# Transformer layer: two SwiGLU FFNs, attention and gated recurrence, PLE, final norm

A Trainium2 kernel in Tile, and a series of changes to it. Each change is traced through the code, then its result is given.

Most activations stay feature-major as `[P, T]` tiles of the 38-slot `blk` pool, and every weight in `plan` is streamed by DMA through three `wraw` slots and split into float32r hi and lo parts in seven `w` slots. `ensure` walks the list of weight items in a fixed order, one or four preparation steps per item, and runs ahead of the matmuls that take the parts. The first two gate and up column blocks of each FFN go through `product8`; the other twenty go through `product7`, which forms them with seven half-size products. Small jobs wait in `side`, which counts down once per contraction step, and many PSUM evacuations wait in `deferred` until `flush`. ScalarE and VectorE are wrapped in `InOrder` and keep program order; the scheduler orders all other work by data dependencies and free slots.

## The inputs

The reference program's inputs, by name, type and shape:

~~~text
x: float32 [1, 1024, 1024]
p: float32 [1, 1, 1024, 256]
rel_bias: float32 [32, 8]
lb_param: float32 [2, 512]
norm_ffn1: float32 [1, 1024]
w_ffn1_in: float32 [1, 1024, 5632]
w_ffn1_out: float32 [1, 2816, 1024]
norm_mix: float32 [1, 1024]
w_in: float32 [1, 1024, 4864]
attn_sinks: float32 [1, 8]
rec_norm: float32 [1, 128]
w_att_proj: float32 [1, 512, 1024]
w_rec_proj: float32 [1, 512, 1024]
w_out: float32 [1, 1024, 1024]
norm_ffn2: float32 [1, 1024]
w_ffn2_in: float32 [1, 1024, 5632]
w_ffn2_out: float32 [1, 2816, 1024]
norm_ple: float32 [1, 1024]
w_ple_gate: float32 [1, 1024, 1024]
w_ple_proj: float32 [1, 256, 1024]
norm_final: float32 [1024]
~~~

## The kernel

This version passes the check below. Parts that the changes do not touch are left out, as marked.

~~~python
from contextlib import ExitStack
import concourse.bass as bass
import concourse.tile as tile
from concourse import bass_utils, mybir
from concourse._compat import with_exitstack
F32 = mybir.dt.float32
F32R = mybir.dt.float32r
I32 = mybir.dt.int32
AF = mybir.ActivationFunctionType
ALU = mybir.AluOpType
AX = mybir.AxisListType
P = 128
T = 1024
HB = 512
D = 1024
DC = D // P
DFF = 2816
FC = DFF // P
PLE = 256
EPS = 1e-6
NEG = -1e30
ATT_SCALE = 64 ** -0.5
C_AQ, C_AK, C_AV, C_RQ, C_RF, C_RI, C_RG, C_GA, C_GB = 0, 512, 640, 768, 1280, 1792, 2304, 2816, 3840
NB = T // P
HALVES = (slice(0, HB), slice(HB, T))
R_FFN1, R_MIX, R_FFN2, R_PLE, R_FINAL, R_LB0, R_LB1, R_REC = 0, 8, 16, 24, 32, 40, 44, 48
N_ROWS = 49
class InOrder:
    def __init__(self, tc, engine):
        self.tc, self.engine = tc, engine
    def __getattr__(self, name):
        method = getattr(self.engine, name)
        def call(*args, **kwargs):
            return self.tc.keep_in_program_order(method(*args, **kwargs))
        return call
class Engines:
    def __init__(self, tc):
        self.tensor, self.sync, self.gpsimd = tc.nc.tensor, tc.nc.sync, tc.nc.gpsimd
        self.scalar, self.vector = InOrder(tc, tc.nc.scalar), InOrder(tc, tc.nc.vector)
@with_exitstack
def kernel_body(ctx: ExitStack, tc: tile.TileContext, x, p, rel_bias, lb_param, norm_ffn1, w_ffn1_in,
                      w_ffn1_out, norm_mix, w_in, attn_sinks, rec_norm, w_att_proj, w_rec_proj, w_out,
                      norm_ffn2, w_ffn2_in, w_ffn2_out, norm_ple, w_ple_gate, w_ple_proj, norm_final,
                      c_ident, c_onehot, c_negrow, c_levels, out):
    nc = Engines(tc)
    const = ctx.enter_context(tc.tile_pool(name="const", bufs=1))
    blk_pool = ctx.enter_context(tc.tile_pool(name="blk", bufs=38))
    stage = ctx.enter_context(tc.tile_pool(name="stage", bufs=3))
    wpool = ctx.enter_context(tc.tile_pool(name="wpool", bufs=7))
    scr_pool = ctx.enter_context(tc.tile_pool(name="scr", bufs=5))
    small = ctx.enter_context(tc.tile_pool(name="small", bufs=3))
    psum = ctx.enter_context(tc.tile_pool(name="psum", bufs=8, space=bass.MemoryType.PSUM))
    dram = ctx.enter_context(tc.tile_pool(name="dram", bufs=1, space=bass.MemoryType.DRAM))
    def blk(dt=F32, name="blk"):
        return blk_pool.tile([P, T], dt, name=name, tag="blk")
    def scr(name="scr"):
        return scr_pool.tile([P, HB], F32, name=name, tag="scr")
    def bank():
        return psum.tile([P, HB], F32, name="ps", tag="ps")
    def f32(t):
        return t.bitcast(F32)
    ident = const.tile([P, P], F32, name="ident")
    nc.sync.dma_start(ident, c_ident)
    levels = const.tile([P, 320], I32, name="levels")
    warm = const.tile([P, 1], F32, name="warm")
    nc.vector.memset(warm, 0.0)
    nc.scalar.activation(warm, warm, AF.Silu)
    def split(src, dt_hi, dt_lo, hi_eng=None, lo_eng=None):
        (hi_eng or nc.scalar.copy)(dt_hi, src)
        (lo_eng or nc.vector).tensor_sub(dt_lo, src, f32(dt_hi))
    GROUPS = (6, 6, 5, 5)
    PAIRED = (0, 4, 1, 5, 2, 6, 3, 7)
    PLAIN = 2
    def cols(w, c, n=P, k0=0, kc=DC):
        return w[k0 * P:(k0 + kc) * P, c:c + n].rearrange("(k p) c -> p k c", p=P)
    def load_cols(*a, **kw):
        return lambda raw: nc.sync.dma_start(raw.rearrange("p (k c) -> p k c", c=P), cols(*a, **kw))
    def load_aq(i):
        def load(raw):
            rv = raw.rearrange("p (k j c) -> p k j c", j=2, c=64)
            for j in range(2):
                nc.sync.dma_start(rv[:, :, j, :], cols(w_in[0], C_AQ + (4 * j + i) * 64, 64))
        return load
    def load_att_proj(c):
        def load(raw):
            for j in range(2):
                nc.sync.dma_start(
                    raw[64 * j:64 * j + 64, :].rearrange("p (k c) -> p k c", c=P),
                    w_att_proj[0, 256 * j:256 * j + 256, c * P:(c + 1) * P].rearrange("(k p) c -> p k c", p=64))
        return load
    def plan_ffn(n, w_up, w_down):
        f0 = 0
        for f in range(FC):
            yield f"gate{n}.{f}", DC, load_cols(w_up, f * P)
            yield f"up{n}.{f}", DC, load_cols(w_up, DFF + f * P)
        for gn in GROUPS:
            for c in range(DC):
                yield f"down{n}.{f0}.{c}", gn, load_cols(w_down, c * P, P, f0, gn)
            f0 += gn
    HEAD = (("ri", C_RI), ("rf", C_RF), ("rq", C_RQ), ("rg", C_RG))
    GATES = [f"g{n}{c}" for c in range(DC) for n in "ab"]
    MIX = ["av", "ak", "aq0", "aq1", *GATES[0:3], "aq2", *GATES[3:6], "aq3"]
    MIX += [f"{n}{hh}" for hh in range(4) for n, _ in HEAD] + GATES[6:]
    def plan_mix():
        c0 = {f"{n}{hh}": c + hh * P for hh in range(4) for n, c in HEAD}
        c0.update({f"g{n}{c}": (C_GA, C_GB)["ab".index(n)] + c * P for c in range(DC) for n in "ab"})
        c0.update({"av": C_AV, "ak": C_AK})
        for key in MIX:
            yield key, DC, load_aq(int(key[2])) if key[:2] == "aq" else load_cols(w_in[0], c0[key])
        for c in range(DC):
            yield f"pa{c}", 4, load_att_proj(c)
            yield f"pb{c}", 4, load_cols(w_rec_proj[0], c * P, P, 0, 4)
        for c in PAIRED:
            yield f"out{c}", DC, load_cols(w_out[0], c * P)
    def plan_ple():
        for r in range(2):
            for c in range(DC):
                yield f"ple{r}.{c}", DC, load_cols(w_ple_gate[0], c * P)
    plan = [*plan_ffn(1, w_ffn1_in[0], w_ffn1_out[0]), *plan_mix(), *plan_ffn(2, w_ffn2_in[0], w_ffn2_out[0]),
            *plan_ple()]
    raws, items, where = [], [], {}
    def plain(key):
        return int(key.split(".")[1]) < PLAIN
    for r, (key, _, _) in enumerate(plan):
        if key[:2] != "up" or plain(key):
            where[key] = len(items)
            items.append((r, key[:4] == "gate" and not plain(key)))
    prepared = [{} for _ in items]
    done = [0, 0]
    def load_to(r):
        while len(raws) < min(r, len(plan)):
            i = len(raws)
            raw = stage.tile([P, plan[i][1] * P], F32, name="wraw", tag="wraw")
            plan[i][2](raw)
            raws.append(raw)
    def parts(src, n, lo_eng=None):
        hi = wpool.tile([P, n], F32R, name="whi", tag="w")
        lo = wpool.tile([P, n], F32R, name="wlo", tag="w")
        split(src, hi, lo, lo_eng=lo_eng)
        return [(hi[:, i:i + HB], lo[:, i:i + HB]) for i in range(0, n, HB)] if n == T else (hi, lo)
    def columns_step(i, r):
        load_to(r + 3)
        n = plan[r][1] * P
        hi = wpool.tile([P, n], F32R, name="whi", tag="w")
        lo = wpool.tile([P, n], F32R, name="wlo", tag="w")
        split(raws[r], hi, lo, lo_eng=nc.gpsimd if plan[r][0][:3] == "ple" else None)
        raws[r] = None
        prepared[i]["w"] = hi, lo
    def halves_step(i, r, step):
        w = prepared[i]
        if step == 1:
            load_to(r + 3)
# ... lines 153 to 159 left out
        elif step == 3:
            s = blk(name="wsum")
            nc.vector.tensor_sub(s[:, 0:HB], raws[r][:, 0:HB], raws[r + 1][:, 0:HB])
            nc.vector.tensor_sub(s[:, HB:T], raws[r][:, HB:T], w.pop("s")[:, HB:T])
            w["S3"], w["S4"] = parts(s, T)
            raws[r] = None
            load_to(r + 4)
        else:
            t = wpool.tile([P, T], F32R, name="whl", tag="w")
            split(raws[r + 1][:, HB:T], t[:, 0:HB], t[:, HB:T])
            w["A22"] = t[:, 0:HB], t[:, HB:T]
            raws[r + 1] = None
            load_to(r + 5)
    def ensure(i, step=1):
        while done < [min(i, len(items) - 1), step] and done[0] < len(items):
            k, n = done
            r, halves = items[k]
            if n == (4 if halves else 1):
                if k == len(items) - 1:
                    return
                done[:] = [k + 1, 0]
                continue
            if halves:
                halves_step(k, r, n + 1)
            else:
                columns_step(k, r)
            done[1] = n + 1
    deferred = []
    def flush():
        while deferred:
            deferred.pop(0)()
    def weights(key):
        i = where[key]
        ensure(i)
        ensure(i + 1)
        flush()
        return prepared[i].pop("w")
    def passes(w, k, xs):
        wh = w[0][:, k * P:(k + 1) * P]
        wl = w[1][:, k * P:(k + 1) * P]
        return (wh, xs[k][0]), (wh, xs[k][1]), (wl, xs[k][0])
    side = []
    def side_step():
        if side:
            side[0][0] -= 1
            if side[0][0] == 0:
                side.pop(0)[1]()
    def gemm_steps(w, kc, xs, ps):
        for k in range(kc):
            for n, (wk, xk) in enumerate(passes(w, k, xs)):
                for b in range(2):
                    nc.tensor.matmul(ps[b], wk, xk[:, HALVES[b]], start=(k == 0 and n == 0),
                                     stop=(k == kc - 1 and n == 2))
            side_step()
            yield
    def product7(key, right, post, before={}):
        i = where[key]
        w = prepared[i]
        def step(n):
            for f in before.get(n, ()):
                f()
        def prod(ps, left, rt, first=True):
            wh, wl = w.pop(left)
            for k in range(4):
                xh, xl = right[k][rt]
                ks = slice(k * P, (k + 1) * P)
                for n, (a, b) in enumerate(((wh, xh), (wh, xl), (wl, xh))):
                    nc.tensor.matmul(ps, a[:, ks], b, start=first and k + n == 0, stop=k == 3 and n == 2,
                                     skip_group_check=not first)
                side_step()
        ensure(i, 2)
        step(1)
        a = bank()
        prod(a, "A11", "B11")
        flush()
        ensure(i, 3)
        step(2)
        b = bank()
# ... lines 238 to 244 left out
        nc.vector.tensor_add(u2, b, p1)
        ensure(i, 4)
        step(4)
        prod(a, "A12", "B21", first=False)
        u4 = scr("u4")
        nc.vector.tensor_add(u4, e, u2)
        ensure(i + 1, 1)
        step(5)
        g = bank()
# ... lines 254 to 258 left out
        post.c22(g, u4)
        ensure(i + 1, 2)
        step(7)
        prod(g, "A22", "T4", first=False)
        post.c12(f, u4)
        deferred.append(lambda: post.c21(g, u2))
    class Halves:
        def __init__(self):
            self.x, self.t = {}, {}
        def put(self, k, hi, lo):
            if k:
                h, l = blk(F32R, "xh"), blk(F32R, "xl")
                ts = [(h[:, sl], l[:, sl]) for sl in HALVES]
            else:
                ts = [(t[:, HALVES[0]], t[:, HALVES[1]]) for t in (blk(F32R, "xhl"), blk(F32R, "xhl2"))]
            for b, sl in enumerate(HALVES):
                hi(sl, ts[b][0])
            for b, sl in enumerate(HALVES):
                lo(sl, ts[b][1], f32(ts[b][0]))
                self.t[f"B{k + 1}{b + 1}"] = ts[b]
        def put_x(self, k):
            x = self.x[k]
            self.put(k, lambda sl, hi: nc.scalar.copy(hi, x[:, sl]),
                     lambda sl, lo, hi: nc.vector.tensor_sub(lo, x[:, sl], hi))
        def parts(self, src, a, b):
            hi, lo = blk(F32R, "xh"), blk(F32R, "xl")
            split(src, hi, lo)
            self.t[a], self.t[b] = [(hi[:, sl], lo[:, sl]) for sl in HALVES]
        def sums(self):
            be, bo = self.x.pop(0), self.x.pop(1)
            self.t13, self.t24 = t13, t24 = blk(name="xsum"), blk(name="xsum")
            nc.vector.tensor_sub(t13[:, 0:HB], be[:, HB:T], be[:, 0:HB])
            nc.vector.tensor_sub(t13[:, HB:T], bo[:, HB:T], be[:, HB:T])
            nc.vector.tensor_add(t24[:, 0:HB], t13[:, HB:T], be[:, 0:HB])
            nc.vector.tensor_sub(t24[:, HB:T], bo[:, 0:HB], t24[:, 0:HB])
        def p24(self):
            self.parts(self.t24, "T2", "T4")
            del self.t24
        def p13(self):
            self.parts(self.t13, "T1", "T3")
            del self.t13
        def all(self):
            self.sums()
            self.p24()
            self.p13()
        def __getitem__(self, n):
            return self.t[n]
    def product8(n, f, xt, order, before={}):
        def step(i):
            for a in before.get(i, ()):
                a()
        if f == 0:
            ensure(where[f"up{n}.{f}"])
        ws_ = [weights(f"gate{n}.{f}"), None]
        pg, pu = [bank(), bank()], [bank(), bank()]
        for i, c in enumerate(order):
            step(i)
            xs = [xt[c % 4][f"B{c // 4 + 1}{b + 1}"] for b in range(2)]
            for j, ps in enumerate((pg, pu)):
                if ws_[j] is None:
                    ws_[j] = weights(f"up{n}.{f}")
                wh, wl = (w[:, c * P:(c + 1) * P] for w in ws_[j])
                for m, (w, part) in enumerate(((wh, 0), (wh, 1), (wl, 0))):
                    for b in range(2):
                        nc.tensor.matmul(ps[b], w, xs[b][part], start=i == 0 and m == 0, stop=i == DC - 1 and m == 2)
                side_step()
        step(DC)
        return pg, pu
    def gemm(key, kc, xs):
        w = weights(key)
        ps = [bank(), bank()]
        for _ in gemm_steps(w, kc, xs, ps):
            pass
        return ps
    def sums(acc, nt=NB):
        v = small.tile([P, nt], F32, name="st_v", tag="st_v")
        for t0 in range(0, nt, 4):
            n = min(4, nt - t0)
            ps = bank()
            for t in range(n):
                nc.tensor.transpose(ps[:, t * P:(t + 1) * P], acc[:, (t0 + t) * P:(t0 + t + 1) * P], ident)
            nc.vector.tensor_reduce(v[:, t0:t0 + n], ps[:, 0:n * P].rearrange("p (t q) -> p t q", q=P), AX.X,
                                    ALU.add)
        return v
    def rsqrt_steps(v, n_feat, nt=NB):
        nc.vector.tensor_scalar(v, v, 1.0 / n_feat, EPS, ALU.mult, ALU.add)
        bits = small.tile([P, nt], I32, name="st_b", tag="st_b")
        nc.vector.tensor_scalar(bits, v.bitcast(I32), -0.5, 1597463007.0, ALU.mult, ALU.add)
        r = bits.bitcast(F32)
        nc.vector.tensor_scalar_mul(v, v, -0.5)
        for _ in range(3):
            yield
            r2 = small.tile([P, nt], F32, name="st_r2", tag="st_r2")
            nc.vector.tensor_mul(r2, r, r)
            nc.vector.tensor_mul(r2, r2, v)
            rn = small.tile([P, nt], F32, name="st_r", tag="st_r")
            nc.vector.scalar_tensor_tensor(rn, r2, 1.5, r, ALU.add, ALU.mult)
            r = rn
        return r
    def rsqrt(v, n_feat, nt=NB):
        steps = rsqrt_steps(v, n_feat, nt)
        while True:
            try:
                next(steps)
            except StopIteration as e:
                return e.value
    def stats(acc, n_feat, nt=NB):
        return rsqrt(sums(acc, nt), n_feat, nt)
    def bcast(r, name):
        rb = blk(name=name)
        for b in range(2):
            ps = bank()
            for t in range(4):
                nc.tensor.transpose(ps[:, t * P:(t + 1) * P], r[:, 4 * b + t:4 * b + t + 1].to_broadcast([P, P]),
                                    ident)
            nc.scalar.copy(rb[:, HALVES[b]], ps)
        return rb
    R = {}
    def stats_later(acc, first_at=5, then=3):
        def first():
            R["r"] = stats(acc, D)
        def second():
            R["rstd"] = bcast(R["r"], "rstd")
        R.pop("rstd", None)
        side.extend([[first_at, first], [then, second]])
    def add_square(acc, h, c):
        if c == 0:
            nc.scalar.activation(acc, h, AF.Square)
        else:
            for b, sl in enumerate(HALVES):
                sq = scr("sq")
                nc.scalar.activation(sq, h[:, sl], AF.Square)
                (nc.vector if b and c == DC - 1 else nc.gpsimd).tensor_add(acc[:, sl], acc[:, sl], sq)
    def prep(h, gcol, name):
        hi = blk(F32R, name + "h")
        lo = blk(F32R, name + "l")
        for sl in HALVES:
            nc.scalar.activation(hi[:, sl], h[:, sl], AF.Copy, scale=gcol)
        for sl in HALVES:
            nc.vector.scalar_tensor_tensor(lo[:, sl], h[:, sl], gcol, f32(hi)[:, sl], ALU.mult, ALU.subtract)
        return hi, lo
    rows = const.tile([64, P], F32, name="rows")
    nc.sync.dma_start(rows[R_FFN1:R_FFN1 + DC, :], norm_ffn1.rearrange("o (c q) -> (o c) q", q=P))
    xcol = {}
    for i, c in enumerate(PAIRED):
        xcol[c] = blk(name="xcol")
        nc.sync.dma_start(xcol[c].rearrange("p (t q) -> p t q", q=P),
                          x[0, :, c * P:(c + 1) * P].rearrange("(t p) q -> p t q", p=P))
        if i == 1:
            load_to(2)
    for r0, src in ((R_MIX, norm_mix), (R_FFN2, norm_ffn2), (R_PLE, norm_ple)):
        nc.sync.dma_start(rows[r0:r0 + DC, :], src.rearrange("o (c q) -> (o c) q", q=P))
    nc.sync.dma_start(rows[R_FINAL:R_FINAL + DC, :], norm_final.rearrange("(c q) -> c q", q=P))
    nc.sync.dma_start(rows[R_LB0:R_LB0 + 8, :], lb_param.rearrange("l (c q) -> (l c) q", q=P))
    nc.sync.dma_start(rows[R_REC:R_REC + 1, :], rec_norm)
    nc.sync.dma_start(levels, c_levels)
    rel_t = const.tile([32, 8], F32, name="rel_t")
    nc.sync.dma_start(rel_t, rel_bias)
    onehot = blk(name="onehot")
    nc.sync.dma_start(onehot[0:32, 0:384], c_onehot)
    nc.sync.dma_start(onehot[0:8, 384:768], c_negrow)
    sinks = const.tile([P, 8], F32, name="sinks")
    nc.sync.dma_start(sinks, attn_sinks.to_broadcast([P, 8]))
    pcol = const.tile([P, N_ROWS], F32, name="pcol")
    def gain(r, c):
        return pcol[:, r + c:r + c + 1]
    ps = bank()
    nc.tensor.transpose(ps[:, 0:DC], rows[0:DC, :], ident[0:DC, 0:DC])
    nc.vector.tensor_copy(pcol[:, 0:DC], ps[:, 0:DC])
    hspill = dram.tile([DC, P, T], F32, name="hspill")
    aspill = dram.tile([2, FC, P, T], F32, name="aspill")
    xv = const.tile([P, NB], F32, name="xv")
    xt = [Halves() for _ in range(4)]
    def take_x(c):
        h = blk(name="hT")
        pair, k = xt[c % 4], c // 4
        ps = [bank(), bank()]
        src = xcol.pop(c)
        for b in range(2):
            for t in range(4):
                nc.tensor.transpose(ps[b][:, t * P:(t + 1) * P], src[:, (4 * b + t) * P:(4 * b + t + 1) * P], ident)
        g = gain(R_FFN1, c)
        pair.put(k, lambda sl, hi: nc.scalar.activation(hi, ps[sl.start // HB], AF.Copy, scale=g),
                 lambda sl, lo, hi: nc.vector.scalar_tensor_tensor(lo, ps[sl.start // HB], g, hi, ALU.mult,
                                                                   ALU.subtract))
        for b, sl in enumerate(HALVES):
            nc.scalar.copy(h[:, sl], ps[b])
        pair.x[k] = blk(name="xe")
        nc.vector.tensor_scalar_mul(pair.x[k], h, g)
        nc.sync.dma_start(hspill[c], h)
    xrow = {}
    def load_rows(ts):
        for t in ts:
            xrow[t] = blk(name="xrow")
            nc.sync.dma_start(xrow[t], x[0, t * P:(t + 1) * P, :])
    def squares(ts):
        for t in ts:
            r = xrow.pop(t)
            nc.scalar.activation(r, r, AF.Square, accum_out=xv[:, t:t + 1])
    def first_rstd():
        R["rstd"] = bcast(rsqrt(xv, D), "rstd")
    def first_units(xt):
        us = [Gated(1, f) for f in range(2)]
        take_x(0)
        take_x(4)
        before = {i: [lambda c=PAIRED[i + 1]: take_x(c)] for i in range(1, 7)}
        before[4].append(xt[0].sums)
        before[5].append(xt[0].p24)
        before[6].append(xt[0].p13)
        us[0].keep(*product8(1, 0, xt, PAIRED, before))
        us[1].keep(*product8(1, 1, xt, PAIRED, {
            0: [xt[1].sums, xt[1].p24], 1: [xt[1].p13], 2: [xt[2].sums, xt[2].p24], 4: [xt[2].p13],
            5: [xt[3].sums, xt[3].p24], 7: [lambda: ensure(where["gate1.2"], 2)]}))
        return {
            2: {1: [lambda: load_rows((0, 1))], 2: [xt[3].p13, lambda: load_rows((2, 3)), lambda: squares((0, 1))],
                3: [lambda: load_rows((4, 5)), lambda: squares((2, 3))],
                4: [lambda: load_rows((6, 7)), lambda: squares((4, 5))], 5: [lambda: squares((6, 7)), first_rstd]},
            3: {4: [us[0].rest], 6: [us[1].rest]}}
    def small_params():
        ps = bank()
        nc.tensor.transpose(ps[:, 0:N_ROWS], rows[0:N_ROWS, :], ident[0:N_ROWS, 0:N_ROWS])
        nc.vector.tensor_copy(pcol[:, DC:], ps[:, DC:N_ROWS])
    lb = const.tile([P, 4], F32, name="lb")
    lb1 = const.tile([P, 4], F32, name="lb1")
    reld = dram.tile([8, P * 384], F32, name="reld")
    def parameters():
        small_params()
        ps = bank()
        nc.tensor.matmul(ps[0:8, 0:384], rel_t, onehot[0:32, 0:384], start=True, stop=True)
        relrow = small.tile([8, 384], F32, name="relrow", bufs=1)
        nc.vector.tensor_add(relrow, ps[0:8, 0:384], onehot[0:8, 384:768])
        nc.sync.dma_start(reld.rearrange("h (r k) -> h r k", k=384),
                            relrow.rearrange("h (o k) -> h o k", o=1).to_broadcast([8, P, 384]))
        lbm = small.tile([P, 4], F32, name="lbm", bufs=1)
        nc.vector.tensor_max(lbm, pcol[:, R_LB0:R_LB0 + 4], pcol[:, R_LB1:R_LB1 + 4])
        lbe = small.tile([P, 2, 4], F32, name="lbe", bufs=1)
        for j, r in enumerate((R_LB0, R_LB1)):
            nc.vector.tensor_sub(lbe[:, j, :], pcol[:, r:r + 4], lbm)
        nc.scalar.activation(lbe, lbe, AF.Exp)
        lbs = small.tile([P, 4], F32, name="lbs", bufs=1)
        nc.vector.tensor_add(lbs, lbe[:, 0, :], lbe[:, 1, :])
        nc.vector.reciprocal(lbs, lbs)
        nc.vector.tensor_mul(lb, lbe[:, 0, :], lbs)
        nc.vector.tensor_scalar(lb1, lb, -1.0, 1.0, ALU.mult, ALU.add)
    side.append([40, parameters])
    class Gated:
        def __init__(self, n, f):
            self.n, self.f = n, f
            self.g, self.u = blk(name="a"), blk(name="u")
        def silu(self, sl):
            nc.scalar.activation(self.g[:, sl], self.g[:, sl], AF.Silu)
        def keep(self, pg, pu):
            for b, sl in enumerate(HALVES):
                nc.scalar.copy(self.g[:, sl], pg[b])
            for b, sl in enumerate(HALVES):
                nc.scalar.copy(self.u[:, sl], pu[b])
        def rest(self):
            nc.vector.tensor_mul(self.g, self.g, R["rstd"])
            nc.scalar.activation(self.g, self.g, AF.Silu)
            self.out()
        def all(self, pg, pu):
            for b, sl in enumerate(HALVES):
                nc.vector.tensor_mul(self.g[:, sl], pg[b], R["rstd"][:, sl])
                self.silu(sl)
            for b, sl in enumerate(HALVES):
                nc.vector.tensor_copy(self.u[:, sl], pu[b])
            self.out()
        def out(self):
            nc.gpsimd.tensor_mul(self.u, self.u, R["rstd"])
            nc.gpsimd.tensor_mul(self.g, self.g, self.u)
            nc.sync.dma_start(aspill[self.n - 1, self.f], self.g)
        def c11(self, a):
            sl = HALVES[0]
            nc.vector.tensor_mul(self.g[:, sl], a, R["rstd"][:, sl])
            self.silu(sl)
        def c22(self, g, u4):
            nc.vector.tensor_add(self.u[:, HALVES[1]], g, u4)
        def c12(self, f, u4):
            sl = HALVES[1]
            nc.vector.tensor_add(self.g[:, sl], f, u4)
            nc.vector.tensor_mul(self.g[:, sl], self.g[:, sl], R["rstd"][:, sl])
            self.silu(sl)
        def c21(self, g, u2):
            nc.vector.tensor_add(self.u[:, HALVES[0]], g, u2)
            self.out()
    def swiglu(n, xt, next_row, after, first):
        araw, gs = {}, {}
        def fetch(f):
            araw[f] = blk(name="araw")
            nc.sync.dma_start(araw[f], aspill[n - 1, f])
        def part(f):
            gs[f] = split_blk(araw.pop(f), "g")
        last = {3: [lambda: fetch(0), lambda: fetch(1)], 6: [lambda: part(0), lambda: fetch(2), lambda: fetch(3)],
                7: [lambda: part(1), lambda: fetch(4)]}
        before = {**first(xt), FC - 1: last}
        for f in range(PLAIN, FC):
            product7(f"gate{n}.{f}", xt, Gated(n, f), before.get(f, {}))
        hT = []
        nxt = []
# ... lines 558 to 561 left out
        for c in range(DC):
            h = blk(name="hT")
            nc.sync.dma_start(h, hspill[c])
            hT.append(h)
        f0 = 0
        for gi, gn in enumerate(GROUPS):
            final = gi == len(GROUPS) - 1
            def down(c, ps, final=final):
                for b, sl in enumerate(HALVES):
                    nc.vector.scalar_tensor_tensor(hT[c][:, sl], ps[b], 0.5, hT[c][:, sl], ALU.mult, ALU.add)
                if final:
                    nxt.append(prep(hT[c], gain(next_row, c), "xg"))
                    add_square(acc, hT[c], c)
                    after(c, hT[c])
# ... lines 576 to 578 left out
            for c in range(DC):
                if not final and c == 0:
                    fetch(f1)
                ps = gemm(f"down{n}.{f0}.{c}", gn, [gs[f] for f in range(f0, f1)])
                deferred.append(lambda c=c, ps=ps, down=down: down(c, ps))
                if not final and c < GROUPS[gi + 1]:
                    if c + 1 < GROUPS[gi + 1]:
                        fetch(f1 + c + 1)
# ... lines 587 to 591 left out
    def split_blk(src, name):
        hi, lo = blk(F32R, name + "h"), blk(F32R, name + "l")
        for sl in HALVES:
            split(src[:, sl], hi[:, sl], lo[:, sl])
        return hi, lo
    def spill(c, h):
        nc.sync.dma_start(hspill[c], h)
    _, xg, acc = swiglu(1, xt, R_MIX, spill, first_units)
    stats_later(acc)
    tasks = {}
    queue = []
    def proj_task(key):
        w = weights(key)
        ps = [bank(), bank()]
        yield from gemm_steps(w, DC, xg, ps)
        deferred.append(lambda: projected(key, ps))
    def projected(key, ps):
        if key in GATES:
            j, c = "ab".index(key[1]), int(key[2:])
            for b, sl in enumerate(HALVES):
                o = scr("gl")
                nc.vector.tensor_mul(o, ps[b], R["rstd"][:, sl])
                nc.sync.dma_start(gspill[j, c, :, sl], o)
        elif key[:2] in ("aq", "ak"):
            o = [[blk(F32R, key) for _ in range(1 if key[1] == "q" else 2)] for _ in range(2)]
            for b, sl in enumerate(HALVES):
                t = scr("qk")
                nc.vector.tensor_mul(t, ps[b], R["rstd"][:, sl])
                for j in range(2):
                    (stack_q if key[1] == "q" else stack_k)(t, o[j], j, sl)
            tasks[key] = o
        else:
            o = blk(name=key)
            for b, sl in enumerate(HALVES):
                nc.vector.tensor_mul(o[:, sl], ps[b], R["rstd"][:, sl])
            tasks[key] = o
    def rows_of(j):
        return slice(64 * j, 64 * j + 64), slice(64 - 64 * j, 128 - 64 * j)
    def stack_q(t, o, j, sl):
        own, other = rows_of(j)
        nc.scalar.copy(o[0][own, sl], t[own, :])
        nc.vector.tensor_sub(o[0][other, sl], t[own, :], f32(o[0])[own, sl])
    def stack_k(t, o, j, sl):
        own, other = rows_of(j)
        nc.scalar.copy(o[0][own, sl], t[own, :])
        nc.scalar.copy(o[0][other, sl], t[own, :])
        nc.vector.tensor_sub(o[1][own, sl], t[own, :], f32(o[0])[own, sl])
        nc.vector.tensor_sub(o[1][other, sl], t[own, :], f32(o[0])[own, sl])
    def pump(n):
        while n and queue:
            try:
                next(queue[0])
                n -= 1
            except StopIteration:
                queue.pop(0)
    def need(name):
        while name not in tasks:
            if not queue:
                flush()
            pump(1)
        return tasks.pop(name)
    def to_tok(src, name):
        o = blk(name=name)
        for b in range(2):
            ps = bank()
            for t in range(4):
                c = 4 * b + t
                nc.tensor.transpose(ps[:, t * P:(t + 1) * P], src[:, c * P:(c + 1) * P], ident)
            nc.scalar.copy(o[:, HALVES[b]], ps)
        return o
    gspill = dram.tile([2, DC, P, T], F32, name="gspill")
    queue += [proj_task(key) for key in MIX]
    bias = [blk(name="bias") for _ in range(2)]
    for j in range(2):
        src = bass.AP(reld.tensor, reld.offset + j * 4 * P * 384 + 127, [[383, P], [P * 384, 4], [1, 256]])
        nc.sync.dma_start(bias[j].rearrange("p (h k) -> p h k", k=256), src)
    avT = need("av")
# ... lines 669 to 672 left out
    def attention(i, u, q, dst):
# ... lines 674 to 676 left out
        for j in range(2):
# ... lines 678 to 693 left out
            else:
                nc.vector.scalar_tensor_tensor(
                    sv[:, j], pv, ATT_SCALE, bj.rearrange("p (o k) -> p o k", o=1).to_broadcast([P, 2, 256]),
                    ALU.mult, ALU.add)
        sink = sinks[:, i:i + 5:4].rearrange("p (j o) -> p j o", o=1).to_broadcast([P, 2, 2])
        m4 = small.tile([P, 2, 2], F32, name="m4", tag="m4")
        nc.vector.tensor_reduce(m4, sv, AX.X, ALU.max)
        nc.vector.tensor_max(m4, m4, sink)
        d4 = small.tile([P, 2, 2], F32, name="d4", tag="d4")
        nc.vector.tensor_sub(d4, sink, m4)
        nm4 = small.tile([P, 2, 2], F32, name="nm4", tag="nm4")
        nc.vector.tensor_scalar_mul(nm4, m4, -1.0)
        den = small.tile([P, 2, 2], F32, name="den", tag="den")
# ... lines 707 to 713 left out
        nc.vector.tensor_tensor(
            out=s.rearrange("p (a k) -> p a k", k=256), in0=s.rearrange("p (a k) -> p a k", k=256),
            in1=den.rearrange("p j (n o) -> p (j n) o", o=1).to_broadcast([P, 4, 256]), op=ALU.mult)
        yield
        sts = []
        for j in range(2):
            pt = bank()
            for a in range(4):
                if n0 == 0 and a == 0:
                    continue
                nc.tensor.transpose(pt[:, a * P:(a + 1) * P], s[:, (4 * j + a) * P:(4 * j + a + 1) * P], ident)
            a0 = P if n0 == 0 else 0
            st = scr("pT")
            nc.scalar.copy(st[:, a0:], pt[:, a0:])
            sts.append(st)
        yield
        po = bank()
# ... lines 731 to 743 left out
    for step in range(16 + 2):
        if step < 16:
            i, u = divmod(step, 4)
            if u == 0:
                q = aq.pop(0) if i == 0 else need(f"aq{i}")
                o = blk(name="att")
                outs.append(o)
            units.append(attention(i, u, q, o))
            next(units[step])
            pump(2)
# ... lines 754 to 756 left out
        if step >= 2:
            next(units[step - 2], None)
            pump(2)
    def hgrn(hh):
# ... lines 761 to 774 left out
        for b in range(2):
# ... lines 776 to 779 left out
            nc.vector.tensor_tensor(
                out=at[:, HALVES[b]].rearrange("p (c t) -> p c t", t=P), in0=ps.rearrange("p (c t) -> p c t", t=P),
                in1=ident.rearrange("p (o t) -> p o t", o=1).to_broadcast([P, 4, P]), op=ALU.mult)
        def upper(x, b):
            return x.rearrange("p (n x b) -> p n x b", x=2, b=b)[:, :, 1, :]
        def fold(x, b, side, factor):
            n = T // b // 2
            v = x.rearrange("p (n x b) -> p n x b", x=2, b=b)[:, :, side, :]
            w = factor[:, 0:2 * n].rearrange("p (n x) -> p n x", x=2)[:, :, 1 - side:2 - side]
            (nc.gpsimd if side else nc.vector).tensor_tensor(out=v, in0=v, in1=w.to_broadcast([P, n, b]), op=ALU.mult)
        def double(factor, n):
            fn = decays[:, T - 2 * n:T - n]
            v = factor[:, 0:2 * n].rearrange("p (n x) -> p n x", x=2)
            nc.vector.tensor_tensor(out=fn.rearrange("p (n x) -> p n x", x=1), in0=v[:, :, 0:1],
                                    in1=v[:, :, 1:2], op=ALU.mult)
            return fn
        def folds(*bs):
            for b in bs:
                fold(k, b, 0, F[b])
        def place(ps_, level, sub, j, c0, nc_, b):
            rows_ = slice(64 * j, 64 * j + 64) if sub else slice(0, P)
            width = 64 if sub else P
            dst = at[rows_, c0 * P:(c0 + nc_) * P].rearrange("p (c t) -> p c t", t=P)
            dst = dst[:, :, width * j:width * j + width].rearrange("p c (n x b) -> p c n x b", x=2, b=b)[:, :, :, 1, :]
            n = width // b // 2
            m0, m1 = level
            nc.vector.copy_predicated(
                dst, levels[rows_, m0:m1].rearrange("p (o n b) -> p o n b", o=1, b=b)
                .to_broadcast([64 if sub else P, nc_, n, b]),
                ps_.rearrange("p c (n b) -> p c n b", b=b))
        decays = blk(name="decays")
# ... lines 811 to 813 left out
        F = {1: f}
# ... lines 815 to 824 left out
        def two_levels(b):
            tiles = [blk(name="q48") for _ in range(2)]
            F[2 * b] = double(F[b], T // b // 2)
            def part(i, g):
                return tiles[i][:, 0:768].rearrange("p (s g u) -> p s g u", g=3, u=32)[:, :, g, :]
# ... lines 830 to 834 left out
            for i, sl in enumerate(HALVES):
                u = upper(q[:, sl], 2 * b).rearrange("p (s n) b -> p s n b", s=8)
                nc.scalar.copy(part(i, 1).rearrange("p s (n b) -> p s n b", b=2 * b), u)
                nc.gpsimd.tensor_tensor(
                    out=part(i, 2).rearrange("p s (n b) -> p s n b", b=2 * b), in0=u,
                    in1=near[:, 8 * i:8 * i + 8].to_broadcast([P, 8, 16 // b, 2 * b]), op=ALU.mult)
            fold(q, 2 * b, 1, F[2 * b])
            F[4 * b] = double(F[2 * b], T // b // 4)
# ... lines 843 to 845 left out
        for b in range(2):
            ps = bank()
            for t in range(4):
                c = 4 * b + t
                nc.tensor.matmul(ps[:, t * P:(t + 1) * P], k[:, c * P:(c + 1) * P], q12[:, c * P:(c + 1) * P],
                                 start=True, stop=True)
            pvs.append(ps.rearrange("p (c g u) -> p c g u", g=2, u=64))
        folds(2)
        for b, pv in enumerate(pvs):
# ... lines 855 to 891 left out
        S = blk(name="S")
# ... lines 893 to 932 left out
    def load_gates(c):
        g = [blk(name="gate") for _ in range(2)]
        for j in range(2):
            nc.sync.dma_start(g[j], gspill[j, c])
        return g
# ... lines 938 to 962 left out
    def residual(c, h, ps):
        for b, sl in enumerate(HALVES):
            nc.vector.tensor_add(h[:, sl], ps[b], h[:, sl])
        pair, k = xt[c % 4], c // 4
        e = pair.x[k] = blk(name="xe")
        nc.scalar.activation(e, h, AF.Copy, scale=gain(R_FFN2, c))
        add_square(acc, h, PAIRED.index(c))
        nc.sync.dma_start(hspill[c], h)
        if c != 6:
            pair.put_x(k)
# ... lines 973 to 978 left out
    side.extend([[1, lambda: R.update(r=stats(acc, D))], [4, lambda: R.update(rstd=bcast(R["r"], "rstd"))]])
    def second_units(xt):
        order = (0, 4, 1, 5, 2, 3, 7, 6)
        us = [Gated(2, f) for f in range(2)]
        ps = product8(2, 0, xt, order, {
            0: [lambda: xt[2].put_x(1)], 2: [xt[0].sums, xt[0].p24], 4: [xt[0].p13], 5: [xt[1].sums], 7: [xt[1].p24]})
        us[0].all(*ps)
        ps = product8(2, 1, xt, order, {
            0: [xt[1].p13], 1: [xt[2].sums, xt[2].p24], 2: [xt[2].p13], 3: [xt[3].sums, xt[3].p24],
            5: [xt[3].p13], 7: [lambda: ensure(where["gate2.2"], 2)]})
        us[1].all(*ps)
        return {}
# ... lines 991 to 1013 left out
    def product(w, kc, xs, sl):
        ps = bank()[:, 0:sl.stop - sl.start]
        for k in range(kc):
            for n, (wk, xk) in enumerate(passes(w, k, xs)):
                nc.tensor.matmul(ps, wk, xk[:, sl], start=(k == 0 and n == 0), stop=(k == kc - 1 and n == 2))
            side_step()
        return ps
    def turn(c, t0, n, hg):
        ps = bank()
        for t in range(n):
            nc.tensor.transpose(ps[:, t * P:(t + 1) * P], hg[:, t * P:(t + 1) * P], ident)
        for t in range(n):
            (nc.scalar.copy if t % 2 else nc.vector.tensor_copy)(
                orow[t0 + t][c // 4][:, c % 4 * P:(c % 4 + 1) * P], ps[:, t * P:(t + 1) * P])
    def final(t0, n, acc):
        v = sums(acc, n)
        yield
        r = yield from rsqrt_steps(v, D, n)
        for t in range(n):
            yield
            o = orow.pop(t0 + t)
            nc.scalar.activation(o[0], o[0], AF.Copy, scale=r[:, t:t + 1])
            nc.vector.tensor_scalar_mul(o[1], o[1], r[:, t:t + 1])
            for b, sl in enumerate(HALVES):
                nc.sync.dma_start(out[0, (t0 + t) * P:(t0 + t + 1) * P, sl], o[b])
    class Unit:
        def __init__(self, c, t0, n, acc, key, fetch):
            self.c, self.t0, self.n, self.acc, self.key, self.fetch = c, t0, n, acc, key, fetch
            self.sl, self.width = slice(t0 * P, (t0 + n) * P), n * P
        def gate(self):
            if self.key not in ws:
                ws[self.key] = weights(self.key)
            self.pg = product(ws[self.key], DC, xg, self.sl)
        def proj(self):
            c = self.c
            self.pp = bank()[:, 0:self.width]
            for k in range(2):
                for i, (j, m) in enumerate(((0, 0), (0, 1), (1, 0))):
                    nc.tensor.matmul(self.pp, wps[k][j][:, c * P:(c + 1) * P], pt[k][m][:, self.sl],
                                     start=(k + i == 0), stop=(k + i == 3))
        def add(self, meanwhile=lambda: None):
            c, acc = self.c, self.acc
            h = hT[c][:, self.sl]
# ... lines 1057 to 1075 left out
        def end(self):
            if self.c == 0:
                for t in range(self.n):
                    if self.t0:
                        orow[self.t0 + t] = [hT[2 * (self.t0 - 4 + t) + b][:, 0:HB] for b in range(2)]
                    else:
                        o = blk(name="orow")
                        orow[t] = [o[:, sl] for sl in HALVES]
            turn(self.c, self.t0, self.n, self.hg)
            if self.c == DC - 1:
                finals.append(final(self.t0, self.n, self.acc))
# ... lines 1087 to 1097 left out
    def finish(wait=False):
        for f in finals:
            for _ in f:
                if not wait:
                    break
# ... lines 1103 to 1124 left out
_INS = ['x', 'p', 'rel_bias', 'lb_param', 'norm_ffn1', 'w_ffn1_in', 'w_ffn1_out', 'norm_mix', 'w_in',
# ... lines 1126 to 1139 left out
    def mask(width, b, low):
        u = np.arange(width).reshape(-1, 2, b)[:, 1, :].reshape(-1)[None, :]
        lev.append(((s % width) // (2 * b) == u // (2 * b)) & low)
# ... lines 1143 to 1150 left out
def kernel(**inputs):
# ... lines 1152 to 1158 left out
    for name, a in [(n, inputs[n]) for n in _INS] + _constants():
        a = _np.ascontiguousarray(a)
        arrays[f"in_{name}_dram"] = a
        args.append(nc.dram_tensor(f"in_{name}_dram", a.shape, _mybir.dt.from_np(a.dtype),
                                   kind="ExternalInput").ap())
    args.append(nc.dram_tensor("out_0_dram", (1, T, D), F32, kind="ExternalOutput").ap())
# ... lines 1165 to 1169 left out
~~~

## The check

Each version is built for the chip and then run in the instruction-level simulator with its race detector on. The run must end, and the outputs must be finite and agree with the reference within bounds. A version can fail by a data race (a PSUM bank conflict among them), a semaphore race, a deadlock, NaN or inf, wrong values, a read of memory that it has not written, or a refusal by the build. The simulator fills memory that was never written with NaN and refuses most reads of bytes that still belong to an earlier tile. Tile gives a tile its slot at its first write; tiles of one tag take their slots in the order in which the code first writes them, while other ready work may be reordered; a deadlock over slots is found when the kernel is built.

## Change 1, to the kernel above

~~~diff
--- before.py
+++ after.py
@@ -307,21 +307,23 @@
         def step(i):
             for a in before.get(i, ()):
                 a()
-        if f == 0:
-            ensure(where[f"up{n}.{f}"])
-        ws_ = [weights(f"gate{n}.{f}"), None]
+        i = where[f"gate{n}.{f}"]
+        ensure(i)
+        ensure(i + 1)
+        flush()
+        ws_ = [prepared[i + j].pop("w") for j in range(2)]
         pg, pu = [bank(), bank()], [bank(), bank()]
         for i, c in enumerate(order):
             step(i)
             xs = [xt[c % 4][f"B{c // 4 + 1}{b + 1}"] for b in range(2)]
             for j, ps in enumerate((pg, pu)):
-                if ws_[j] is None:
-                    ws_[j] = weights(f"up{n}.{f}")
                 wh, wl = (w[:, c * P:(c + 1) * P] for w in ws_[j])
                 for m, (w, part) in enumerate(((wh, 0), (wh, 1), (wl, 0))):
                     for b in range(2):
                         nc.tensor.matmul(ps[b], w, xs[b][part], start=i == 0 and m == 0, stop=i == DC - 1 and m == 2)
                 side_step()
+            if i >= DC - 2:
+                ensure(where[f"gate{n}.{f}"] + i - DC + 4)
         step(DC)
         return pg, pu
     def gemm(key, kc, xs):
@@ -411,12 +413,8 @@
     nc.sync.dma_start(rows[R_FINAL:R_FINAL + DC, :], norm_final.rearrange("(c q) -> c q", q=P))
     nc.sync.dma_start(rows[R_LB0:R_LB0 + 8, :], lb_param.rearrange("l (c q) -> (l c) q", q=P))
     nc.sync.dma_start(rows[R_REC:R_REC + 1, :], rec_norm)
-    nc.sync.dma_start(levels, c_levels)
     rel_t = const.tile([32, 8], F32, name="rel_t")
     nc.sync.dma_start(rel_t, rel_bias)
-    onehot = blk(name="onehot")
-    nc.sync.dma_start(onehot[0:32, 0:384], c_onehot)
-    nc.sync.dma_start(onehot[0:8, 384:768], c_negrow)
     sinks = const.tile([P, 8], F32, name="sinks")
     nc.sync.dma_start(sinks, attn_sinks.to_broadcast([P, 8]))
     pcol = const.tile([P, N_ROWS], F32, name="pcol")
@@ -481,14 +479,22 @@
     lb = const.tile([P, 4], F32, name="lb")
     lb1 = const.tile([P, 4], F32, name="lb1")
     reld = dram.tile([8, P * 384], F32, name="reld")
+    rel1 = dram.tile([8, 384], F32, name="rel1")
+    onehots = []
+    def load_onehot():
+        nc.sync.dma_start(levels, c_levels)
+        onehot = blk(name="onehot")
+        nc.sync.dma_start(onehot[0:32, 0:384], c_onehot)
+        nc.sync.dma_start(onehot[0:8, 384:768], c_negrow)
+        onehots.append(onehot)
     def parameters():
         small_params()
         ps = bank()
+        onehot = onehots.pop()
         nc.tensor.matmul(ps[0:8, 0:384], rel_t, onehot[0:32, 0:384], start=True, stop=True)
         relrow = small.tile([8, 384], F32, name="relrow", bufs=1)
         nc.vector.tensor_add(relrow, ps[0:8, 0:384], onehot[0:8, 384:768])
-        nc.sync.dma_start(reld.rearrange("h (r k) -> h r k", k=384),
-                            relrow.rearrange("h (o k) -> h o k", o=1).to_broadcast([8, P, 384]))
+        nc.sync.dma_start(rel1, relrow)
         lbm = small.tile([P, 4], F32, name="lbm", bufs=1)
         nc.vector.tensor_max(lbm, pcol[:, R_LB0:R_LB0 + 4], pcol[:, R_LB1:R_LB1 + 4])
         lbe = small.tile([P, 2, 4], F32, name="lbe", bufs=1)
@@ -500,7 +506,11 @@
         nc.vector.reciprocal(lbs, lbs)
         nc.vector.tensor_mul(lb, lbe[:, 0, :], lbs)
         nc.vector.tensor_scalar(lb1, lb, -1.0, 1.0, ALU.mult, ALU.add)
-    side.append([40, parameters])
+    def spread():
+        for h in range(8):
+            nc.sync.dma_start(reld[h:h + 1, :].rearrange("h (r k) -> (h r) k", k=384),
+                              rel1[h:h + 1, :].to_broadcast([P, 384]))
+    side.extend([[200, load_onehot], [28, parameters], [28, spread]])
     class Gated:
         def __init__(self, n, f):
             self.n, self.f = n, f
~~~

The change has `product8` take gate and up weights together and prepare two later items at its end, and delays the `onehot` and `reld` work through `side`. Two things are to be checked: whether the `w` slots that `ensure` writes during each `product8` can be freed without work queued behind those writes, and whether `load_onehot`, `parameters` and `spread` run before their results are read.

Items 0 to 3 are the gate and up columns of `f` = 0 and 1, two `w` tiles each; items 4 and 5 are `gate1.2` and `gate1.3`. In the second `product8`, `ensure(where[f"gate{n}.{f}"] + i - DC + 4)` at `i` = 7 is `ensure(5)`. It runs steps 3 and 4 of item 4, then step 1 of item 5. Item 4's seven operands, hi and lo of 512 columns, fill 7 × 1024 columns: all seven slots.

Item 5's hi copy needs an eighth, so ScalarE stops in program order, and VectorE stops at the matching `tensor_sub`. Only `product7`, traced later, reads item 4. There `xt[3].p13` splits `T1` and `T3` in `step(2)`, `p1` must leave bank `a` before `A12` is added, and `post.c22(g, u4)` precedes `A22`. All of that stands behind the stopped copy, so no slot returns and the circle closes.

The `side` work is in order: it fires at 200, 228 and 256 steps, and `product8` plus the printed `prod` calls give 32 + 20 × 12 = 272.

Verdict: it deadlocks.

Result: the version deadlocked.

~~~text
DeadlockException: Deadlock detected!
Tile whi_614 (needed by I-616, InstTensorCopy from kernel.py::34) is waiting for a slot of tag 'w' of pool 'wpool' (bufs=7); all of that tag's slots are held by whi_577, whi_584, whi_603, whl_609, wlo_578, wlo_585, wlo_604.
Tile wraw_818 (needed by I-819, InstDMACopy from kernel.py::77) is waiting for a slot of tag 'wraw' (without tag= or offset=, a tile's tag is its name) of pool 'stage' (bufs=3); all of that tag's slots are held by wraw_575, wraw_607, wraw_612.
If the tiles on a line above must be live at the same time, raise bufs= for their tag or give some of them another tag.
  line 1175, in kernel: with _tile.TileContext(nc) as tc:
~~~

## Change 2, to the kernel above

~~~diff
--- before.py
+++ after.py
@@ -307,21 +307,23 @@
         def step(i):
             for a in before.get(i, ()):
                 a()
-        if f == 0:
-            ensure(where[f"up{n}.{f}"])
-        ws_ = [weights(f"gate{n}.{f}"), None]
+        i = where[f"gate{n}.{f}"]
+        ensure(i)
+        ensure(i + 1)
+        flush()
+        ws_ = [prepared[i + j].pop("w") for j in range(2)]
         pg, pu = [bank(), bank()], [bank(), bank()]
         for i, c in enumerate(order):
             step(i)
             xs = [xt[c % 4][f"B{c // 4 + 1}{b + 1}"] for b in range(2)]
             for j, ps in enumerate((pg, pu)):
-                if ws_[j] is None:
-                    ws_[j] = weights(f"up{n}.{f}")
                 wh, wl = (w[:, c * P:(c + 1) * P] for w in ws_[j])
                 for m, (w, part) in enumerate(((wh, 0), (wh, 1), (wl, 0))):
                     for b in range(2):
                         nc.tensor.matmul(ps[b], w, xs[b][part], start=i == 0 and m == 0, stop=i == DC - 1 and m == 2)
                 side_step()
+            if f < PLAIN - 1 and i >= DC - 2:
+                ensure(where[f"gate{n}.{f}"] + i - DC + 4)
         step(DC)
         return pg, pu
     def gemm(key, kc, xs):
@@ -455,8 +457,10 @@
         for t in ts:
             r = xrow.pop(t)
             nc.scalar.activation(r, r, AF.Square, accum_out=xv[:, t:t + 1])
+    def first_r():
+        R["r"] = rsqrt(xv, D)
     def first_rstd():
-        R["rstd"] = bcast(rsqrt(xv, D), "rstd")
+        R["rstd"] = bcast(R["r"], "rstd")
     def first_units(xt):
         us = [Gated(1, f) for f in range(2)]
         take_x(0)
@@ -467,12 +471,12 @@
         before[6].append(xt[0].p13)
         us[0].keep(*product8(1, 0, xt, PAIRED, before))
         us[1].keep(*product8(1, 1, xt, PAIRED, {
-            0: [xt[1].sums, xt[1].p24], 1: [xt[1].p13], 2: [xt[2].sums, xt[2].p24], 4: [xt[2].p13],
-            5: [xt[3].sums, xt[3].p24], 7: [lambda: ensure(where["gate1.2"], 2)]}))
+            0: [xt[1].sums, xt[1].p24], 1: [xt[1].p13], 2: [xt[2].sums, xt[2].p24, lambda: load_rows((0, 1))],
+            4: [xt[2].p13, lambda: squares((0, 1)), lambda: load_rows((2, 3))], 5: [xt[3].sums, xt[3].p24],
+            6: [lambda: squares((2, 3)), lambda: load_rows((4, 5))], 7: [lambda: ensure(where["gate1.2"], 2)]}))
         return {
-            2: {1: [lambda: load_rows((0, 1))], 2: [xt[3].p13, lambda: load_rows((2, 3)), lambda: squares((0, 1))],
-                3: [lambda: load_rows((4, 5)), lambda: squares((2, 3))],
-                4: [lambda: load_rows((6, 7)), lambda: squares((4, 5))], 5: [lambda: squares((6, 7)), first_rstd]},
+            2: {1: [lambda: squares((4, 5)), lambda: load_rows((6, 7)), xt[3].p13],
+                3: [lambda: squares((6, 7)), first_r], 5: [first_rstd]},
             3: {4: [us[0].rest], 6: [us[1].rest]}}
     def small_params():
         ps = bank()
@@ -481,14 +485,22 @@
     lb = const.tile([P, 4], F32, name="lb")
     lb1 = const.tile([P, 4], F32, name="lb1")
     reld = dram.tile([8, P * 384], F32, name="reld")
+    rel1 = dram.tile([8, 384], F32, name="rel1")
+    onehots = []
+    def load_onehot():
+        nc.sync.dma_start(levels, c_levels)
+        onehot = blk(name="onehot")
+        nc.sync.dma_start(onehot[0:32, 0:384], c_onehot)
+        nc.sync.dma_start(onehot[0:8, 384:768], c_negrow)
+        onehots.append(onehot)
     def parameters():
         small_params()
         ps = bank()
+        onehot = onehots.pop()
         nc.tensor.matmul(ps[0:8, 0:384], rel_t, onehot[0:32, 0:384], start=True, stop=True)
         relrow = small.tile([8, 384], F32, name="relrow", bufs=1)
         nc.vector.tensor_add(relrow, ps[0:8, 0:384], onehot[0:8, 384:768])
-        nc.sync.dma_start(reld.rearrange("h (r k) -> h r k", k=384),
-                            relrow.rearrange("h (o k) -> h o k", o=1).to_broadcast([8, P, 384]))
+        nc.sync.dma_start(rel1, relrow)
         lbm = small.tile([P, 4], F32, name="lbm", bufs=1)
         nc.vector.tensor_max(lbm, pcol[:, R_LB0:R_LB0 + 4], pcol[:, R_LB1:R_LB1 + 4])
         lbe = small.tile([P, 2, 4], F32, name="lbe", bufs=1)
@@ -500,7 +512,11 @@
         nc.vector.reciprocal(lbs, lbs)
         nc.vector.tensor_mul(lb, lbe[:, 0, :], lbs)
         nc.vector.tensor_scalar(lb1, lb, -1.0, 1.0, ALU.mult, ALU.add)
-    side.append([40, parameters])
+    def spread():
+        for h in range(8):
+            nc.sync.dma_start(reld[h:h + 1, :].rearrange("h (r k) -> (h r) k", k=384),
+                              rel1[h:h + 1, :].to_broadcast([P, 384]))
+    side.extend([[200, load_onehot], [28, parameters], [28, spread]])
     class Gated:
         def __init__(self, n, f):
             self.n, self.f = n, f
~~~

The change restructures weight look-ahead in `product8`, moves `load_rows` and `squares` earlier, splits `first_rstd`, and builds `reld` through `rel1` in delayed `side` steps. Two things are to be checked: whether the earlier `xrow` tiles get `blk` slots without waiting on later work, and whether `rel1` and every row of `reld` are written before `spread` and the `bias` loads read them.

On entering the second `product8`, `blk` holds 16 `B` tiles, four T tiles, six `xe` and two of `us[0]`: 28 of 38. Rows 0 and 1 at step 2 make 33. Steps 4 and 6 trace `squares` of the held pair before loading the next, so each pair is released by earlier ScalarE work; between steps the count reaches 37 with two pairs held. Step 7 adds one weight sum and `us[1]` two tiles: 38 with one pair. After that the four `B12` tiles are free, because `B12` enters `product7` only through the T sums, so rows 6 and 7 and `xt[3].p13` fit. The look-ahead runs only for `f` = 0; in the first FFN its `ensure(3)` at `i` = 7 brings an eighth `w` tile, and matmuls already traced free the first four. At `step(7)` of the second unit the eighth waits for TensorE matmuls whose operands are already split.

`side` fires `load_onehot`, `parameters` and `spread` at 200, 228 and 256 steps. `parameters` writes all 8 × 384 elements of `rel1`. `spread` reads each row and fills 128 × 384 elements, one row of `reld`, for `h` = 0 to 7. The `bias` loads are traced after `swiglu(1, ...)`, which makes at least 32 + 20 × 12 + 22 × 8 = 448 steps. Data dependencies make each DMA wait for the completion of the one it reads from.

Verdict: it passes the check.

Result: the version passed the check.

## Change 3, on top of change 2

~~~diff
--- before.py
+++ after.py
@@ -322,7 +322,7 @@
                     for b in range(2):
                         nc.tensor.matmul(ps[b], w, xs[b][part], start=i == 0 and m == 0, stop=i == DC - 1 and m == 2)
                 side_step()
-            if f < PLAIN - 1 and i >= DC - 2:
+            if i >= DC - 2:
                 ensure(where[f"gate{n}.{f}"] + i - DC + 4)
         step(DC)
         return pg, pu
@@ -413,12 +413,8 @@
     nc.sync.dma_start(rows[R_FINAL:R_FINAL + DC, :], norm_final.rearrange("(c q) -> c q", q=P))
     nc.sync.dma_start(rows[R_LB0:R_LB0 + 8, :], lb_param.rearrange("l (c q) -> (l c) q", q=P))
     nc.sync.dma_start(rows[R_REC:R_REC + 1, :], rec_norm)
-    nc.sync.dma_start(levels, c_levels)
     rel_t = const.tile([32, 8], F32, name="rel_t")
     nc.sync.dma_start(rel_t, rel_bias)
-    onehot = blk(name="onehot")
-    nc.sync.dma_start(onehot[0:32, 0:384], c_onehot)
-    nc.sync.dma_start(onehot[0:8, 384:768], c_negrow)
     sinks = const.tile([P, 8], F32, name="sinks")
     nc.sync.dma_start(sinks, attn_sinks.to_broadcast([P, 8]))
     pcol = const.tile([P, N_ROWS], F32, name="pcol")
~~~

The change drops the `f < PLAIN - 1` condition on the look-ahead in `product8` and removes the opening loads of `levels` and `onehot`. Two things are to be checked: whether `load_onehot` fills `levels` and `onehot` before every reader, and whether the `w` slots that `ensure` writes at the end of the last `product8` can be freed without work queued behind those writes.

`side` starts as 200, 28 and 28 steps, and only `side[0]` counts down. `load_onehot` runs at step 200, and `parameters` pops `onehots` at step 228. Two `product8` calls give 32 steps and the three printed `prod` calls give 20 × 12 = 240 inside `swiglu(1, ...)`; `levels` is read in `hgrn`, after it. The loads come before their readers.

In the second `product8`, `where["gate1.1"]` is 2. At `i` = 6 the look-ahead is `ensure(4)`, `step(7)` brings `gate1.2` to step 2, and at `i` = 7 it is `ensure(5)`: steps 3 and 4 of `gate1.2`, then step 1 of `gate1.3`. The seven operands of `gate1.2`, 2 × 512 columns each, fill all seven `w` slots.

The hi copy of `gate1.3` waits for an eighth. It holds ScalarE, and its `tensor_sub` holds VectorE, both kept in program order. `gate1.2` is read only in `product7`, which needs `xt[3].p13` in its `step(1)`, the `p1` copy before `A12`, and `post.c22(g, u4)` before `A22`. These are queued behind the copy, so neither side can move.

Verdict: it deadlocks.

Result: the version deadlocked.

~~~text
DeadlockException: Deadlock detected!
Tile whi_630 (needed by I-632, InstTensorCopy from kernel.py::34) is waiting for a slot of tag 'w' of pool 'wpool' (bufs=7); all of that tag's slots are held by whi_593, whi_600, whi_619, whl_625, wlo_594, wlo_601, wlo_620.
Tile wraw_818 (needed by I-819, InstDMACopy from kernel.py::77) is waiting for a slot of tag 'wraw' (without tag= or offset=, a tile's tag is its name) of pool 'stage' (bufs=3); all of that tag's slots are held by wraw_591, wraw_623, wraw_628.
If the tiles on a line above must be live at the same time, raise bufs= for their tag or give some of them another tag.
  line 1177, in kernel: with _tile.TileContext(nc) as tc:
~~~

## Change 4, to the kernel above

~~~diff
--- before.py
+++ after.py
@@ -307,9 +307,11 @@
         def step(i):
             for a in before.get(i, ()):
                 a()
-        if f == 0:
-            ensure(where[f"up{n}.{f}"])
-        ws_ = [weights(f"gate{n}.{f}"), None]
+        i = where[f"gate{n}.{f}"]
+        ensure(i)
+        ensure(i + 1)
+        flush()
+        ws_ = [prepared[i + j].pop("w") for j in range(2)]
         pg, pu = [bank(), bank()], [bank(), bank()]
         for i, c in enumerate(order):
             step(i)
~~~

The change makes `product8` prepare and take its gate and up weights together at entry, instead of fetching the up weights inside the loop. Two things are to be checked: whether `prepared[i]` and `prepared[i + 1]` each hold an untaken `"w"` at entry, and whether the `gate` steps that `ensure` now emits later get `w` slots without waiting on work queued behind them.

`plan_ffn` yields `gate{n}.{f}` and `up{n}.{f}` side by side, and for `f` below `PLAIN` = 2 both enter `items`, so `i + 1` is the up item. Neither is halved: each gets one `columns_step`, which stores `prepared[i]["w"]`. Both `ensure` calls stand before the pops, `done` never moves back, and the `weights` call left in the loop is not reached, since neither entry of `ws_` is `None`. Each pop meets its own untaken pair.

At the second entry, items 2 and 3 bring eight tiles to seven slots; the eighth waits for matmuls of the first `product8`, already issued. At `step(7)`, `ensure(where["gate1.2"], 2)` emits steps 1 and 2. Seven operands of 2 × 512 columns take seven slots, three of them in steps 3 and 4, so four fall here beside the four of items 2 and 3.

The eighth waits for the `i` = 7 matmuls. They run on TensorE, outside `InOrder`, and read `w` tiles and `B` parts already split, into banks already open. In the second FFN the last operand, `xt[2].put_x(1)`, is split at step 0 of the first unit. Nothing behind the waiting split is needed.

Verdict: it passes the check.

Result: the version passed the check.

## Change 5, on top of change 2

~~~diff
--- before.py
+++ after.py
@@ -413,12 +413,8 @@
     nc.sync.dma_start(rows[R_FINAL:R_FINAL + DC, :], norm_final.rearrange("(c q) -> c q", q=P))
     nc.sync.dma_start(rows[R_LB0:R_LB0 + 8, :], lb_param.rearrange("l (c q) -> (l c) q", q=P))
     nc.sync.dma_start(rows[R_REC:R_REC + 1, :], rec_norm)
-    nc.sync.dma_start(levels, c_levels)
     rel_t = const.tile([32, 8], F32, name="rel_t")
     nc.sync.dma_start(rel_t, rel_bias)
-    onehot = blk(name="onehot")
-    nc.sync.dma_start(onehot[0:32, 0:384], c_onehot)
-    nc.sync.dma_start(onehot[0:8, 384:768], c_negrow)
     sinks = const.tile([P, 8], F32, name="sinks")
     nc.sync.dma_start(sinks, attn_sinks.to_broadcast([P, 8]))
     pcol = const.tile([P, N_ROWS], F32, name="pcol")
~~~

The change removes the opening loads of `levels` and `onehot`, leaving `load_onehot` as the only code that loads them. Two things are to be checked: whether the `side` countdown runs `load_onehot` before `parameters` pops `onehots` and before `copy_predicated` reads `levels`, and whether no remaining code refers to the removed outer `onehot`.

`side` holds `[200, load_onehot]`, `[28, parameters]` and `[28, spread]`, and `side_step` counts only `side[0]`. `load_onehot` therefore runs at step 200 and appends one tile; `parameters` pops it at step 228. Both fall inside `swiglu(1, ...)`: two `product8` calls make 2 × 16 steps, and the three printed `prod` calls, four steps each, make 20 × 12 = 240 over twenty `product7` calls, 272 in all. `copy_predicated` reads `levels` in `hgrn`, traced after that. The DMAs write `levels`, `onehot[0:32, 0:384]` and `onehot[0:8, 384:768]`, exactly what is read, and each reader waits for its DMA. The Trainium skill, "DMA: Bandwidth & Descriptors", takes the full completion count as the sign that data has landed.

Inside `tile_block_kernel` the name `onehot` is left in two functions. In `load_onehot` it is a local bound by `blk(name="onehot")`; in `parameters` it is a local bound by `onehots.pop()` before the matmul and the `tensor_add` that use it. The list gets one append and one pop. `levels` itself is still allocated by `const.tile([P, 320], I32, name="levels")`, so `place` reads an existing tile.

Verdict: it passes the check.

Result: the version passed the check.

## Change 6, on top of change 5

~~~diff
--- before.py
+++ after.py
@@ -307,22 +307,22 @@
         def step(i):
             for a in before.get(i, ()):
                 a()
-        i = where[f"gate{n}.{f}"]
-        ensure(i)
-        ensure(i + 1)
-        flush()
-        ws_ = [prepared[i + j].pop("w") for j in range(2)]
+        if f == 0:
+            ensure(where[f"up{n}.{f}"])
+        ws_ = [weights(f"gate{n}.{f}"), None]
         pg, pu = [bank(), bank()], [bank(), bank()]
         for i, c in enumerate(order):
             step(i)
             xs = [xt[c % 4][f"B{c // 4 + 1}{b + 1}"] for b in range(2)]
             for j, ps in enumerate((pg, pu)):
+                if ws_[j] is None:
+                    ws_[j] = weights(f"up{n}.{f}")
                 wh, wl = (w[:, c * P:(c + 1) * P] for w in ws_[j])
                 for m, (w, part) in enumerate(((wh, 0), (wh, 1), (wl, 0))):
                     for b in range(2):
                         nc.tensor.matmul(ps[b], w, xs[b][part], start=i == 0 and m == 0, stop=i == DC - 1 and m == 2)
                 side_step()
-            if f < PLAIN - 1 and i >= DC - 2:
+            if i >= DC - 2:
                 ensure(where[f"gate{n}.{f}"] + i - DC + 4)
         step(DC)
         return pg, pu
~~~

The change returns `product8` to fetching its weights through `weights`, the up weights inside the loop, and applies the closing `ensure` look-ahead for every `f`. Two things are to be checked: whether the `w` slots written by the look-ahead at `f == PLAIN - 1` can be freed without work queued behind those writes, and whether `product7` finds each prepared part it pops, still unreleased.

In the second `product8`, `weights("up1.1")` at `i` = 0 calls `ensure(3)` and `ensure(4)`, so step 1 of `gate1.2`, item 4, is already emitted. `step(7)` brings it to step 2. At `i` = 7 the look-ahead is `ensure(2 + 7 - 8 + 4)` = `ensure(5)`: steps 3 and 4 of item 4, then step 1 of `gate1.3`. The tiles of `gate1.1` and `up1.1` are freed by matmuls already issued, but item 4's seven operands of 2 × 512 columns then fill all seven `w` slots.

The hi copy of `gate1.3` needs an eighth. ScalarE keeps program order and stops there; VectorE stops at the `tensor_sub` that reads it. Item 4's slots return only through `product7`, which needs `xt[3].p13` from its `step(1)`, the `p1` copy before `A12`, and `post.c22(g, u4)` before `A22`. All three are behind the stopped copy, so the wait is circular.

`prepared[4]` keeps each part under its own key, and only `prod` pops them, so `product7` finds them all, unreleased. That is the fullness that holds the copy.

Verdict: it deadlocks.

Result: the version deadlocked.

~~~text
DeadlockException: Deadlock detected!
Tile whi_630 (needed by I-632, InstTensorCopy from kernel.py::34) is waiting for a slot of tag 'w' of pool 'wpool' (bufs=7); all of that tag's slots are held by whi_471, whi_600, whi_619, whl_625, wlo_472, wlo_601, wlo_620.
Tile wraw_818 (needed by I-819, InstDMACopy from kernel.py::77) is waiting for a slot of tag 'wraw' (without tag= or offset=, a tile's tag is its name) of pool 'stage' (bufs=3); all of that tag's slots are held by wraw_469, wraw_623, wraw_628.
If the tiles on a line above must be live at the same time, raise bufs= for their tag or give some of them another tag.
  line 1177, in kernel: with _tile.TileContext(nc) as tc:
~~~
